# A change to a kernel

A Trainium2 kernel in raw Bass. Each change is traced through the code before it is run; then its result is given, and at the end why.

## The inputs

From the reference program:

~~~python
D_MODEL = 1024
BATCH = 1
SEQ = 512
DEPTH = 1
CHUNK = 64
GMLP_BLOCK = 128
GMLP_WIDTH = D_MODEL
GMLP_GROUPS = 8
GMLP_GROUP_DIM = GMLP_WIDTH // GMLP_GROUPS
MLSTM_HEADS = 4
MLSTM_HEAD_DIM = 256
MLSTM_WIDTH = MLSTM_HEADS * MLSTM_HEAD_DIM
CONV_K = 4
FFN_DIM = 4 * D_MODEL
EPS = 1e-6
OFF_U = 0
OFF_V = OFF_U + GMLP_WIDTH
OFF_Q = OFF_V + GMLP_WIDTH
OFF_K = OFF_Q + MLSTM_WIDTH
OFF_MV = OFF_K + MLSTM_WIDTH
OFF_O = OFF_MV + MLSTM_WIDTH
OFF_I = OFF_O + MLSTM_WIDTH
OFF_F = OFF_I + MLSTM_HEADS
OFF_GA = OFF_F + MLSTM_HEADS
OFF_GB = OFF_GA + D_MODEL
IN_COLS = OFF_GB + D_MODEL
_first_inputs = first_inputs
_narrow_inputs = first_inputs
DEPTH_2 = 2
HEAD_DIM = 64
A_HEADS = 4
DILATED_PATTERNS = ((128, 1), (512, 4), (2048, 16))
WIN_BLOCK = 64
B_HEADS = 8
MLA_Q_LORA = 384
MLA_KV_LORA = 256
MLA_NOPE = 64
MLA_ROPE = 32
MLA_V = 64
ROPE_THETA = 10000.0
C_HEADS = 4
DIFF_QK = 32
DIFF_V = 64
D_FF = 2816
QUERY_BLOCK = 128
NEG_INF = -1e30
def setup_inputs(seed=0):
    out = dict(first_inputs(seed))
    for name, value in second_inputs(seed + 1).items():
        if name != "x":
            out[name + "_2"] = value
    return out
def setup_inputs(seed=0):
    import zlib
    import numpy as np
    out = dict(_drawn_inputs(seed))
    spreads = {}
    factors = {'conv_b': 6.487,
     'ffn1_norm_2': 8.0,
     'mix_norm_2': 8.0,
     'mla_q_norm_2': 8.0,
     'mla_w_uq_2': 5.788,
     'mla_kv_norm_2': 8.0,
     'diff_lambda_q1_2': 8.0,
     'diff_lambda_k1_2': 8.0,
     'diff_lambda_q2_2': 8.0,
     'diff_lambda_k2_2': 8.0,
     'diff_head_norm_2': 41.789,
     'ffn2_norm_2': 8.0,
     'final_norm_2': 8.061}
    for name, (base, spread) in spreads.items():
        noise = np.random.default_rng([zlib.crc32(name.encode()), seed]).standard_normal(out[name].shape)
        drawn = base * np.exp(spread * noise) if base else spread * noise
        out[name] = __import__('jax').numpy.asarray(drawn.astype(out[name].dtype))
    for name, factor in factors.items():
        out[name] = (out[name] * factor).astype(out[name].dtype)
    return out
~~~

## The kernel

This version passes the check below. Parts that the changes do not touch are left out, as marked.

~~~python
import math
from contextlib import ExitStack
import numpy as np
import concourse.bass as bass
from concourse import mybir
F32 = mybir.dt.float32
I32 = mybir.dt.int32
ACT = mybir.ActivationFunctionType
ALU = mybir.AluOpType
AX_X = mybir.AxisListType.X
P = 128
S = 512
ST = S // P
D = 1024
# ... lines 15 to 51 left out
TILES_1 = [("v", 8), ("mix", 8), ("mv", 8), ("cell", 16)]
# ... lines 53 to 55 left out
LAYER_CHUNKS = sum(n for _, n in CHUNKS_2)
LAYER_TILES = sum(n for _, n in TILES_2)
assert LAYER_CHUNKS % RING == 0 and LAYER_TILES % BANKS == 0
SHAPES = {"uq": (3, 9, 6, 6)}
# ... lines 60 to 68 left out
FIRST_PAIRS = sum(n for _, n in FIRST_PRODUCTS)
# ... lines 70 to 76 left out
    for layer in range(LAYERS):
# ... lines 78 to 80 left out
    for name, layer, n, groups in phases:
# ... lines 82 to 87 left out
SEVENS, SEVEN_CHUNKS = seven_order()
SEVEN_AT = {x: n for n, x in enumerate(SEVENS)}
SEVEN_CHUNK_AT = {x[:3]: n for n, x in enumerate(SEVEN_CHUNKS)}
def half_turns():
    halves = []
    for n, (name, _, pair) in enumerate(SEVENS):
# ... lines 94 to 107 left out
SQUARES = {x: sum(n for _, n in SQUARE_COUNTS[:at]) for at, (x, _) in enumerate(SQUARE_COUNTS)}
# ... lines 109 to 115 left out
def tile_places():
    found, counts, at = {}, {}, 0
    for name, n in TILES_1 + TILES_2:
        for _ in range(n):
            t = counts.get(name, 0)
            found[name, t] = at
            counts[name] = t + 1
            at += 1
    return found
TILE_AT = tile_places()
H_ORDER = [0, 4, 1, 5, 2, 6, 3, 7]
COLS_1 = [("b_ada", 48), ("norm1", 8), ("conv_w", 64), ("conv_b", 16), ("ln_g", 8),
          ("ln_b", 8), ("hn_g", 8), ("norm2", 8), ("final1", 8), ("final2", 8), ("inv_freq", 1),
          ("sin_sign", 1), ("q_a", 2), ("q_c", 2)]
COL1 = starts(COLS_1, [])
N_COLS_1 = sum(n for _, n in COLS_1)
COLS_2 = [("ffn_a", 8), ("mix", 8), ("qn", 3), ("kvn", 2), ("ffn_b", 8), ("head", 1), ("neg_lam", 1)]
COL2 = starts(COLS_2, [])
N_COLS_2 = sum(n for _, n in COLS_2)
# ... lines 135 to 145 stand in the diff
    kind, g = ATT_GROUPS[n // ST]
    return kind, g, n % ST
OUT_SUMS_AT = [-3, -2, 3, 5]
WINDOW_AT = [0, 1, 2, 3, 0, 1, 2, 0]
A_STEPS = [n for n in range(ATT_STEPS) if step(n)[0] == "A"]
def pair_ending(n):
    if 0 <= n < ATT_STEPS and n % ST == ST - 1 and ATT_GROUPS[n // ST] in MIX_TILE:
# ... lines 153 to 159 stand in the diff
        found[key] = (len(found), engine, reads[engine])
        reads[engine] += 1
    for layer in range(LAYERS):
        for n in range(ATT_STEPS + 7):
            if 0 <= n - 3 < ATT_STEPS:
# ... lines 165 to 174 stand in the diff
    return MIX_ORDER[j] - 6 if j is not None and MIX_ORDER[j] > 5 else None
TURN = turn_uses()
TURN_BANKS = (4, 5, 7)
TURN_READS = {at: (engine, n) for at, engine, n in TURN.values()}
Q_IN, KV_IN, PE_IN, QC_IN, KC_IN, QA_IN, KA_IN = 0, 3, 5, 6, 8, 10, 12
def build(nc: bass.Bass, A: dict, out: bass.AP):
    with ExitStack() as ctx:
        names = {}
        def sb(name, shape, dtype=F32):
            return ctx.enter_context(nc.sbuf_tensor(name, shape, dtype))
        def sem(name):
            if name not in names:
                names[name] = ctx.enter_context(nc.semaphore(name))
            return names[name]
        h = sb("h", [P, DT, S])
# ... lines 190 to 197 left out
        ps = ctx.enter_context(nc.psum_tensor("ps", [P, 8, S], F32))
        ident, swap, ones = consts[:, IDENT, :], consts[:, SWAP, :], consts[:, ONES, :]
        def part(at, tiles, width=S):
            return arena[:, at:at + tiles * width].rearrange("p (t s) -> p t s", t=tiles)
        merged = part(0, 8)
        qf = part(4096, 8)
        kf = part(8192, 8)
        mv = part(12288, 4, D)
        so = part(16384, 8)
        tmp = part(20480, 4)
        first_sq = part(4096, 8)
        neg_m = part(22528, 4)
        e_mt = part(24576, 4)
# ... lines 211 to 216 left out
        v_tok = part(4096, 4, D)
        first_v = part(8192, 2, 4 * S)
        gu = kf
        ws_t = part(12288, GROUPS, P)
        bs_row = part(13312, GROUPS, P)
        mix_base = part(14336, GROUPS, P)
        hid1 = part(0, FF_TILES)
# ... lines 224 to 240 left out
        cell_rows = nc.dram_tensor("cell_rows", (HEADS, 2, S), F32, kind="Internal").ap()
        hid2 = part(0, F_TILES)
# ... lines 243 to 245 left out
        square_of = part(27392, 2)
# ... lines 247 to 252 left out
        proj = part(0, 14)
        v_ac = part(7168, ST)
        v_b = part(9216, ST)
        q_b = part(11264, B_HEADS)
        k_b = part(15360, B_HEADS)
        probs = part(19456, 6)
        mixed = [proj[:, 10, :], proj[:, 11, :], proj[:, 12, :], arena[:, 26624:27136], proj[:, 7, :], proj[:, 8, :],
                 proj[:, 13, :], proj[:, 6, :]]
        qr = xn[:, 2:4, :]
        def prob(unit):
            return probs[:, unit % 8, :] if unit % 8 < 6 else qr[:, unit % 2, :]
        def bias_a(n):
            if n == 3:
                return proj[:, Q_IN:Q_IN + 2, :]
            at = (4, 6, 0)[WINDOW_AT[n]]
# ... lines 268 to 273 stand in the diff
        lam_in = sb("lam_in", [P, LAYERS, 4, 32])
        lam_w = sb("lam_w", [P, 32])
        lam_s = sb("lam_s", [P, 4])
        pos_i = arena[:, 28416:28416 + S + ST].bitcast(I32)
        probs_t = [arena[:, at:at + ST * S].rearrange("p (t s) -> p t s", t=ST) for at in (29696, 31744, 0, 22528)]
        minima = sb("minima", [P, 8])
        sums_p = sb("sums_p", [P, 2, 2, ST])
        inv_p = sb("inv_p", [P, 2, 2, ST])
        other = sb("other", [P, 2, 3, ST])
        def sums_of(chunk_number):
            if chunk_number >= FIRST_PAIRS:
                return sums[:, chunk_number % 2, :]
            at = ((16384, 18432) if chunk_number < 8 else (12288, 30720))[chunk_number % 2]
            return arena[:, at:at + 4 * S]
        def summed(chunk_number, product):
            if chunk_number < FIRST_PAIRS:
                return sem("pool_summed"), 4 * chunk_number + "dcbf".index(product) + 1
# ... lines 291 to 304 left out
        def wait(eng, name, value):
            if not (isinstance(value, int) and value <= 0):
                eng.wait_ge(sem(name), value)
# ... lines 308 to 310 left out
        def wait_bank(pe, name, t, it=0, per_it=0, layer=0):
            b, before = bank(name, t, it, per_it, layer)
            wait(pe, f"evacuated{b}", before)
# ... lines 314 to 316 left out
        def evacuated_count(name, t, layer=0):
# ... lines 318 to 321 left out
        def bank_ap(name, t, layer=0):
            return ps[:, TILE_AT[name, t] % BANKS + (BANKS if name in ("mix", "uq", "turn", "uk", "uv") else 0), :]
        def joins(n):
            return sum(1 for m in range(n) if step(m)[0] == "C")
        def turn_bank(key):
            return ps[:, TURN_BANKS[TURN[key][0] % 3], :]
# ... lines 328 to 334 left out
        def wait_turn_read(eng, key):
            _, engine, n = TURN[key]
            eng.wait_ge(sem(f"turns_{engine}"), n + 1)
        def last_turn(layer, j, u):
            return max((k for k in TURN if k[:2] == (layer, "turn") and k[3] == u and pair_of(k[2]) == j),
                       key=lambda k: TURN[k][0])
        def steps(eng, total, per_body, body, peel=0):
            full = total // per_body
            for it in range(full):
                body(it, range(per_body))
            if total % per_body:
                body(full, range(total % per_body))
        def wait_tile(eng, name, u, it=0, layer=0):
            K, upc, total, per = SHAPES[name]
# ... lines 349 to 353 left out
            else:
                mids = [x for x in range(per) if (x * K + K) % upc]
                all_mids = sum(1 for x in range(total) if (x * K + K) % upc)
                eng.wait_ge(sem(f"{name}_tile"), mids.index(u) + 1 + it * len(mids) + layer * all_mids)
        def pe_product(pe, name, moving, layer=0, between=None):
            K, upc, total, per = SHAPES[name]
            per_chunks = per * K // upc
            def body(it, places):
                for u in places:
# ... lines 363 to 375 left out
                    if between is not None:
                        between(it * per + u)
            steps(nc.tensor, total, per, body)
        def pe_token_product(pe, name, half, tile_base, layer=0, between=None):
            for c in range(2):
                wait_chunk(pe, name, 2 * half + c, layer=layer)
            for st in range(ST):
# ... lines 383 to 392 left out
                if between is not None:
                    between(st)
        def wait_token_tile(eng, name, half, st, layer=0, halves=2):
# ... lines 396 to 411 left out
        def act_square(act, q, slot_buf, src, scale=1.0):
            wait(act, "sq_added", q - 1)
            nc.scalar.activation(slot_buf, src, ACT.Square, scale=scale).then_inc(sem("sq_made"), 1)
        def dve_add_square(dve, q, slot_buf, into=None):
            total = ssq[:, :] if into is None else into
            dve.wait_ge(sem("sq_made"), q + 1)
            nc.vector.tensor_tensor(total, total, slot_buf, ALU.add).then_inc(sem("sq_added"), 1)
            dve.drain()
        def pe_busy(bank, n):
            for _ in range(n):
# ... lines 422 to 439 left out
        def _(sp):
            def load_one(name, src, units, total, layer):
                for c in range(total):
                    slot, before = chunk(name, c, 0, 0, layer)
                    wait(sp, f"used{slot}", before)
                    nc.sync.dma_start(ring[:, slot, 0:units * UNIT], src[layer * total + c, :, :])\
                        .then_inc(sem(f"landed{slot}"), 16)
            def load_down(name, src, layer):
                for c in range(3 * DOWN_PAIRS):
                    slot, before = chunk(name, c, 0, 0, layer)
                    cols_c = 4 * len(DOWN_QUADS[c % 3]) * UNIT
                    wait(sp, f"used{slot}", before)
# ... lines 452 to 457 left out
            for name, c in ORDER_1:
# ... lines 459 to 462 left out
                wait(sp, f"used{slot}", before)
# ... lines 464 to 482 left out
        def _(pool):
# ... lines 484 to 516 left out
            for hd in range(HEADS):
                for which, places in enumerate((neg_m, e_mt)):
                    row = cell_rows[hd:hd + 1, which, :].to_broadcast([P, S])
# ... lines 520 to 527 left out
            for hd in range(HEADS):
                total = cell_total(hd)
                for j in range(ST):
                    wait_evacuated(pool, "cell", ST * hd + j)
                wait(pool, "cell_sums", hd - 1)
                nc.gpsimd.tensor_tensor(total, cell_w(hd, 0)[:, P:S], cell_w(hd, 1), ALU.add)
                pool.drain()
                nc.gpsimd.tensor_tensor(total[:, P:S - P], total[:, P:S - P], cell_w(hd, 2), ALU.add)
                pool.drain()
                nc.gpsimd.tensor_tensor(total[:, 2 * P:S - P], total[:, 2 * P:S - P], cell_w(hd, 3), ALU.add)\
                    .then_inc(sem("cell_total"), 1)
            def window(layer, n):
                place = WINDOW_AT[n]
                if n == 3:
                    wait_evacuated(pool, "uq", 5, layer=layer)
                elif place in WINDOW_AT[:n]:
                    last = n - 1 - WINDOW_AT[n - 1::-1].index(place)
                    pool.wait_ge(sem("minima"), UNITS_2 * layer + 2 * A_STEPS[last] + 2)
                nc.gpsimd.dma_start(bias_a(n), A["log_c"][n, :, :, :]).then_inc(sem(f"windows{place}"), 16)
            def bias(layer, n):
                place = WINDOW_AT[n]
                uses = WINDOW_AT.count(place) * layer + WINDOW_AT[:n + 1].count(place)
                pool.wait_ge(sem(f"windows{place}"), 16 * uses)
                every = dist[:, n % ST:n % ST + 1, :].to_broadcast([P, 2, S])
                nc.gpsimd.tensor_tensor(bias_a(n), bias_a(n), every, ALU.add).then_inc(sem("biases"), 1)
# ... lines 553 to 583 left out
        def _(pe):
# ... lines 585 to 592 left out
            def seven(name, layer, pair, groups, operand, ready=None, order="aebdgcf", by_quads=False, plain_first=False, ahead=None,
# ... lines 594 to 597 left out
                if last is not None:
                    homes["f"] = (3, 1)
                opened = set(opened)
                if half_last(number) is not None:
                    pe.wait_ge(sem("pair_taken"), half_last(number) + 1)
                read = ahead(bank0) if ahead is not None else {}
                for n, quads in enumerate(groups):
# ... lines 605 to 607 left out
                    if last is not None and last_chunk:
# ... lines 609 to 617 left out
                    for product, i in places:
                        at, half = homes[product]
                        out_ap = ps[:, bank0 + at, half * HALF:(half + 1) * HALF]
                        place = {"a": 0, "e": 1, "g": 3}.get(product)
                        if place is not None:
                            w = ring[:, slot, place * width + i * UNIT:place * width + (i + 1) * UNIT]
# ... lines 624 to 629 left out
                        if ready is not None:
# ... lines 631 to 636 left out
                        if last_chunk and product == "a" and i == len(quads) - 1:
                            mm.then_inc(sem("pair_a"), 1)
                            if last is not None:
                                pe.wait_ge(sem("first_taken"), number + 1)
                        elif last is not None and last_chunk and product in "bdg" and i == len(quads) - 1:
# ... lines 642 to 675 left out
            for g in range(GROUPS):
                wait_bank(pe, "mix", g)
                pe.wait_ge(sem("v_normed"), ST)
                for nb in range(ST):
                    mm = nc.tensor.matmul(bank_ap("mix", g)[:, nb * P:(nb + 1) * P], v_tok[:, nb, g * P:(g + 1) * P],
                                          ws_t[:, g, :], start=True, stop=True)
                mm.then_inc(sem("mix_tile"), 1)
            for p in range(4):
                if p == 1:
                    for t in range(ST, 2 * ST):
                        wait_evacuated(pe, "mix", t)
# ... lines 687 to 694 left out
            def spread_rows(st):
                if st == 1:
                    pe.wait_ge(sem("rows_ready"), 1)
                    pe.wait_ge(sem("pair_taken"), FIRST_PAIRS)
                    for i in range(ST):
                        mm = nc.tensor.matmul(ps[:, 7, i * HEADS:(i + 1) * HEADS], rows[:, 2, i * P:(i + 1) * P],
                                              ident[0:HEADS, 0:HEADS], start=True, stop=True)
# ... lines 702 to 714 left out
            def cell_values(hd):
                for v in range(VT):
                    wait(pe, "cell_gated", VT * (hd - 1) + v + 1)
# ... lines 718 to 724 left out
                wait(pe, "cell_floor", hd)
# ... lines 726 to 729 left out
            def cell_squares(hd):
                wait(pe, "cell_var_read", hd)
# ... lines 732 to 807 left out
            def out2_operand(product, q):
                low, high = mixed[OUT_ROWS[q]], mixed[OUT_ROWS[q + 4]]
# ... lines 810 to 828 left out
            def end_turn(place, blocks, done=True):
                half, st = place
                at = end_bank(half, st)
                for block in blocks:
                    u = END_TILES[half][block]
                    mm = nc.tensor.transpose(ps[:, at, block * P:(block + 1) * P], xn[:, u, st * P:(st + 1) * P], ident)
# ... lines 835 to 841 left out
            def end_first():
                pe.wait_ge(sem("pair_taken"), len(SEVENS) - 1)
                pe.wait_ge(sem("xg"), DT * 3 * LAYERS + 4)
                for place, _ in END_BANKS[:3]:
                    end_turn(place, range(4))
                pe.wait_ge(sem("sq_added"), end_squares + 6)
                end_sums(ssq, first=True)
            def end_last():
                pe.wait_ge(sem("last_read"), 1)
                pe.wait_ge(sem("xg"), DT * 3 * LAYERS + 6)
                for place, _ in END_BANKS[3:6]:
                    end_turn(place, (0, 1), False)
                pe.wait_ge(sem("sq_made"), end_squares + 7)
                end_sums(square_of[:, 0, :])
                pe.wait_ge(sem("sq_made"), end_squares + 8)
                end_sums(square_of[:, 1, :], last=True).then_inc(sem("nrm_sum"), 1)
                pe.wait_ge(sem("last_gained"), 2)
                for place, _ in END_BANKS[3:6]:
                    end_turn(place, (2, 3))
# ... lines 861 to 887 left out
            for layer in range(LAYERS):
# ... lines 889 to 910 left out
                def token_pair(t):
# ... lines 912 to 921 left out
                    for product in order:
                        at, half = homes[product]
                        out_ap = ps[:, bank0 + at, half * HALF:(half + 1) * HALF].rearrange("p (o s) -> p o s", o=2)
                        place = {"a": 0, "e": 1, "g": 3}.get(product)
                        if product == "d" and t == 0:
                            pe.wait_ge(*summed(1 + min(SEVEN_CHUNK_AT["in_v", layer, c] for c in range(2)), product))
                        for q in range(4):
                            x = up_operand(product, q)[:, t * P:(t + 1) * P]
                            if place is not None:
                                w = ring[:, 0:4:3, place * S + q * UNIT:place * S + (q + 1) * UNIT]
# ... lines 932 to 968 left out
                def scores(n):
                    kind, g, i = step(n)
# ... lines 971 to 976 left out
                    if n > 1:
                        name = "exps" if step(n - 2)[0] == "B" else "minima"
                        pe.wait_ge(sem(name), UNITS_2 * layer + 2 * (n - 2) + 2)
                    if kind == "B" and i == 0 and g == 0:
# ... lines 981 to 984 left out
                    for u in range(2):
                        if kind == "A":
                            r = slice(64 * u, 64 * u + 64)
                            q, k = proj[r, QA_IN + g, qs], proj[r, KA_IN + g, :]
                        elif kind == "C":
                            r = slice(64 * (g % 2) + 32 * u, 64 * (g % 2) + 32 * u + 32)
                            q, k = proj[r, QC_IN + g // 2, qs], proj[r, KC_IN + g // 2, :]
                        else:
                            q, k = q_b[:, 2 * g + u, qs], k_b[:, 2 * g + u, :]
                        mm = nc.tensor.matmul(ps[:, 2 * (n % 2) + u, :], q, k, start=True, stop=True)
                    mm.then_inc(sem("scores"), 1)
                def turn(n):
                    kind, _, i = step(n)
                    for u in ((i % 2,) if kind == "C" else (0, 1)):
                        unit = 2 * n if kind == "C" else 2 * n + u
                        if kind == "C":
                            pe.wait_ge(sem("joined"), 16 * layer + joins(n) + 1)
                        else:
                            pe.wait_ge(sem("exps"), UNITS_2 * layer + unit + 1)
                        wait_turn_bank(pe, (layer, "turn", n, u))
                        for kt in range(ST):
# ... lines 1006 to 1017 stand in the diff
                            elif kind == "C":
# ... lines 1019 to 1034 stand in the diff
                    wait_turn_bank(pe, (layer, "head", c))
                    nc.tensor.matmul(turn_bank((layer, "head", c)), consts[:, HEAD_ONES, :], head_tmp[:, 0, :],
                                     start=True, stop=True).then_inc(sem("turned"), 1)
                for n in range(ATT_STEPS + 7):
                    if n < ATT_STEPS:
# ... lines 1040 to 1049 stand in the diff
                          "aefdcbg" if p == 0 else "aebdgcf", by_quads=p == 0)
                ffn("b", 3 * layer + 2, layer)
            end_last()
        @block.scalar
        def _(act):
            def take_first(number):
                act.wait_ge(sem("pair_a"), number + 1)
                wait(act, "pair_taken", number)
                nc.scalar.activation(gate_of(number)[:, 2, :], ps[:, 4 * half_of(number) + 3, 0:HALF], ACT.Copy)\
                    .then_inc(sem("first_taken"), 1)
            def first_pairs(name, places, function, used=None):
                n = dict(FIRST_PRODUCTS)[name]
                for p in range(n):
                    number = SEVEN_AT[name, 0, p]
                    take_first(number)
                    act.wait_ge(sem("pair_taken"), number + 1)
                    if used is not None:
                        wait(act, used, 2 * p - 2)
# ... lines 1068 to 1115 left out
            for p in range(8):
                take_first(SEVEN_AT["qk", 0, p])
                for t in (2 * p, 2 * p + 1):
                    act.wait_ge(sem("convolved"), t + 1)
                    dst = qf[:, t, :] if t < 8 else kf[:, t - 8, :]
                    nc.scalar.activation(dst, tmp[:, t % 4, :], ACT.Silu).then_inc(sem("qk_silu"), 1)
# ... lines 1122 to 1185 left out
            for p in range(DOWN_PAIRS):
# ... lines 1187 to 1193 left out
                for i, u in enumerate((p, p + 4)):
                    at = SQUARES["a", 0] + 4 * p + 2 * i
                    first, second = (xn[:, 3, :], xn[:, 7, :]) if p < 3 else (square_of[:, 0, :], square_of[:, 1, :])
                    act_square(act, at, first, h[:, u, :])
                    act_square(act, at + 1, second, h[:, u, :], cols[:, COL1["final1"] + u:COL1["final1"] + u + 1])
            def root(name, layer, dst, width, power=-0.5):
                act.wait_ge(sem("row_sum"), ROW_AT[name, layer] + 1)
                nc.scalar.activation(dst, row_bank_ap(name, layer), ACT.Ln, bias=eps_col, scale=1.0 / width)\
                    .then_inc(sem("row_read"), 1)
                act.drain()
                nc.scalar.activation(dst, dst, ACT.Exp, scale=power).then_inc(sem("row_root"), 1)
# ... lines 1205 to 1213 left out
            def ffn(tag, layer, gain):
# ... lines 1215 to 1231 left out
                for p in range(DOWN_PAIRS):
                    take_first(SEVEN_AT["down_" + tag, layer, p])
                    base = SQUARES[("m", layer) if tag == "a" else ("a", layer + 1)]
                    if (tag, layer, p) == ("b", LAYERS - 1, DOWN_PAIRS - 1):
                        for i, u in enumerate((p + 4, p)):
                            act.wait_ge(sem("h_made"), DT * (at + 1) + 2 * p + i + 1)
                            act_square(act, base + 2 * p + i, square_of[:, i, :], h[:, u, :])
# ... lines 1239 to 1241 left out
                    for i, u in enumerate((p, p + 4)):
                        act_square(act, base + 2 * p + i, square_of[:, i, :], h[:, u, :])
# ... lines 1244 to 1246 left out
            for layer in range(LAYERS):
                ffn("a", layer, gain_of("mix", layer))
                def square_in(name, t):
                    act.wait_ge(sem("projected"), 14 * layer + t + 1)
                    q = SQUARES[name, layer] + t - (KV_IN if name == "kv" else Q_IN)
                    act_square(act, q, square_of[:, t % 2, :], proj[:, t, :])
# ... lines 1253 to 1276 left out
                                                    scale=SCALE_B)
                    else:
                        last = nc.scalar.activation(qr[:, t, :], bank_ap("uq", t), ACT.Copy, scale=SCALE_B)
                    last.then_inc(evacuated("uq", t), 1)
                for t in range(4):
                    act.wait_ge(sem("uk_tile"), 4 * layer + t + 1)
                    nc.scalar.activation(k_b[0:64, 2 * t, :], bank_ap("uk", t)[0:64], ACT.Copy)
                    nc.scalar.activation(k_b[64:128, 2 * t + 1, :], bank_ap("uk", t)[64:128], ACT.Copy)\
                        .then_inc(evacuated("uk", t), 1)
                for t in range(ST):
                    if t < ST - 1:
                        act.wait_ge(sem("uv_tile"), 3 * layer + t + 1)
                    else:
                        slot, before = chunk("ukv", 0, 0, 0, layer)
                        act.wait_ge(sem(f"used{slot}"), before + 1)
# ... lines 1292 to 1306 stand in the diff
                def turned(n):
                    kind, g, i = step(n)
# ... lines 1309 to 1315 stand in the diff
                    wait_turned(act, (layer, "norm", j))
                    wait(act, "mixed", 8 * layer + j - 1)
                    nc.scalar.activation(spread_inv[:, j % 2, :], turn_bank((layer, "norm", j)), ACT.Copy)\
                        .then_inc(sem("turns_act"), 1)
                def head_square(c):
                    act.wait_ge(sem("mixed"), 8 * layer + MIX_ORDER.index(6 + c) + 1)
                    nc.scalar.activation(head_tmp[:, 0, :], mixed[6 + c], ACT.Square).then_inc(sem("head_sq"), 1)
                def head_root(c):
                    wait_turned(act, (layer, "head", c))
                    nc.scalar.activation(head_tmp[:, 1, :], turn_bank((layer, "head", c)), ACT.Ln, bias=eps_col,
                                         scale=1.0 / 64).then_inc(sem("turns_act"), 1)
                    act.drain()
                    nc.scalar.activation(head_tmp[:, 1, :], head_tmp[:, 1, :], ACT.Exp, scale=-0.5)\
                        .then_inc(sem("head_root"), 1)
                for n in range(ATT_STEPS + 8):
                    if n < ATT_STEPS:
# ... lines 1332 to 1343 stand in the diff
                    gained((p, p + 4), gain_of("ffn_b", layer))
                    for i, u in enumerate((p, p + 4)):
                        act_square(act, SQUARES["b", layer] + 2 * p + i, square_of[:, i, :], h[:, u, :])
                ffn("b", layer, gain_of("ffn_a", layer + 1) if layer + 1 < LAYERS
                    else lambda u: cols[:, COL1["final2"] + u:COL1["final2"] + u + 1])
            act_norm(act, N_LAST)
            act.drain()
            for n, (place, engine) in enumerate(END_BANKS):
                if engine == "act":
                    act.wait_ge(sem("end_turned"), n + 1)
                    nc.scalar.activation(end_row(*place), ps[:, end_bank(*place), :], ACT.Copy,
                                         scale=nrm[:, 2, place[1]:place[1] + 1]).then_inc(sem("result_act"), 1)
        @block.vector
        def _(dve):
            nc.vector.memset(ssq[:, :], 0.0)
# ... lines 1359 to 1383 left out
            def wait_used(chunk_number):
                name, layer, c, _ = SEVEN_CHUNKS[chunk_number]
                slot, before = chunk(name, c, 0, 0, layer)
                dve.wait_ge(sem(f"used{slot}"), before + 1)
            def two(ap):
                return ap.rearrange("p (o s) -> p o s", o=1).to_broadcast([P, 2, HALF])
# ... lines 1390 to 1436 left out
            def take_first_pair(name, p):
                wait(dve, "first_read", 2 * min(SEVEN_AT[name, 0, p], 16))
# ... lines 1439 to 1505 left out
            for layer in range(LAYERS):
                at = N_COLS_1 + layer * N_COLS_2
                neg, head = at + COL2["neg_lam"], at + COL2["head"]
# ... lines 1509 to 1513 left out
                nc.vector.tensor_scalar(cols[:, head:head + 1], cols[:, head:head + 1], 1.0 - LAMBDA_INIT[layer],
# ... lines 1515 to 1524 left out
            nc.vector.reciprocal(nrm[:, 1, :], nrm[:, 0, :]).then_inc(sem("v_var"), 1)
# ... lines 1526 to 1531 left out
            for g in range(GROUPS):
                dve.wait_ge(sem("mix_tile"), g + 1)
                base = mix_base[:, g:g + 1, :].to_broadcast([P, ST, P])
                nc.vector.scalar_tensor_tensor(merged[:, g, :].rearrange("p (b t) -> p b t", b=ST),
                                               bank_ap("mix", g).rearrange("p (b t) -> p b t", b=ST),
                                               cols[:, COL1["ln_g"] + g:COL1["ln_g"] + g + 1], base,
                                               ALU.mult, ALU.add).then_inc(evacuated("mix", g), 1)
# ... lines 1539 to 1561 left out
            def convolve(t, made):
                wait(dve, "qk_silu", t - 3)
# ... lines 1564 to 1615 left out
            def cell_out(hd):
# ... lines 1617 to 1629 left out
                nc.vector.reciprocal(e_mt[:, hd, :], e_mt[:, hd, :]).then_inc(sem("cell_recip"), 1)
# ... lines 1631 to 1709 left out
            for p in range(DOWN_PAIRS):
# ... lines 1711 to 1719 left out
                if last:
# ... lines 1721 to 1723 left out
                    for dst, x, y in ((t1, b12, b11), (t3, b22, b12), (t2, b22, t1), (t4, b21, t2)):
                        nc.vector.tensor_tensor(dst, x, y, ALU.subtract).then_inc(sem("xg0_sums"), 1)
                        dve.drain()
                    next_sums(c + len(FF_QUADS) + 1)
                for i in range(2):
                    at = SQUARES["a", 0] + 4 * p + 2 * i
                    first, second = (xn[:, 3, :], xn[:, 7, :]) if p < 3 else (square_of[:, 0, :], square_of[:, 1, :])
# ... lines 1731 to 1761 left out
            pos_r, turns = square_of[:, 0, :], square_of[:, 1, :]
# ... lines 1763 to 1809 left out
            def ffn(tag, layer, idx):
# ... lines 1811 to 1847 left out
                for p in range(DOWN_PAIRS):
# ... lines 1849 to 1864 left out
                    for i in range(2):
                        dve_add_square(dve, base + 2 * p + i, square_of[:, i, :])
            for layer in range(LAYERS):
                now[0] = layer
                ffn("a", layer, 3 * layer + 1)
                def rope(dst, count, bank, temp):
                    dve.wait_ge(sem("swapped"), count)
                    nc.vector.tensor_tensor(temp, ps[:, bank, :], sin_t, ALU.mult)
                    nc.vector.tensor_tensor(dst, dst, cos_t, ALU.mult)
                    dve.drain()
                    return nc.vector.tensor_tensor(dst, dst, temp, ALU.add)
                def add_in(name, t):
                    q = SQUARES[name, layer] + t - (KV_IN if name == "kv" else Q_IN)
                    dve_add_square(dve, q, square_of[:, t % 2, :])
                for p in range(IN_PAIRS):
# ... lines 1880 to 1882 left out
                    elif p == 5:
                        rope(proj[:, PE_IN, :], 3 * layer + 1, 4 * half_of(number) + 3, square_of[:, 0, :])\
# ... lines 1885 to 1887 left out
                    if p == 0:
                        wait_root("m")
                        for st in range(ST):
                            at = nc.vector.tensor_tensor_reduce(rq[:, 0:P], rs[:, st * P:(st + 1) * P], ident, 1.0, 0.0,
# ... lines 1892 to 1894 left out
                    for t, made in ((2 * p, first_tile()), (2 * p + 1, up_w[:, 0, :])):
                        by = {QC_IN: ("q_c", 0), QC_IN + 1: ("q_c", 1), QA_IN: ("q_a", 0), QA_IN + 1: ("q_a", 1)}.get(t)
                        by = cols[:, COL1[by[0]] + by[1]:COL1[by[0]] + by[1] + 1] if by is not None else 1.0
# ... lines 1898 to 1928 left out
                for t in range(2):
                    b = BANKS + bank("turn", t, 0, 0, layer)[0]
                    rope(qr[:, t, :], 3 * layer + 2 + t, b, square_of[:, t, :]).then_inc(evacuated("turn", t), 1)
                def least(n):
                    kind, g, i = step(n)
                    dve.wait_ge(sem("scores"), ATT_STEPS * layer + n + 1)
                    if n == 3:
                        dve.wait_ge(sem("q_placed"), 16 * B_HEADS * (layer + 1))
                    for u in range(2):
                        unit = 2 * n + u
                        src, out_min = ps[:, 2 * (n % 2) + u, :], minima[:, unit % 8:unit % 8 + 1]
                        if kind == "A":
                            a = A_STEPS.index(n)
                            dve.wait_ge(sem("biases"), 2 * ST * layer + a + 1)
                            last = nc.vector.tensor_tensor_reduce(prob(unit), src, bias_a(a)[:, u, :],
                                                                  SLOPES[2 * (2 * g + u)], 3.0e38, ALU.add, ALU.min, out_min)
                        elif kind == "C":
                            last = nc.vector.tensor_tensor_reduce(prob(unit), src, dist[:, i, :],
                                                                  SLOPES[2 * g + 1], 3.0e38, ALU.add, ALU.min, out_min)
                        else:
                            last = nc.vector.tensor_reduce(out_min, src, AX_X, ALU.max, negate=True)
                        last.then_inc(sem("minima"), 1)
# ... lines 1951 to 1957 stand in the diff
                    nc.vector.scalar_tensor_tensor(by, one, col("neg_lam"), inv, ALU.mult, ALU.mult)
                    dve.drain()
                    first, second = prob(2 * n), prob(2 * n + 1)
# ... lines 1961 to 1973 stand in the diff
                    dve.wait_ge(sem("weighed"), 8 * layer + j + 1)
                    wait_turn_read(dve, (layer, "norm", j))
                    nc.vector.tensor_tensor(mixed[MIX_ORDER[j]], ps[:, 6, :], spread_inv[:, j % 2, :], ALU.mult)\
                        .then_inc(sem("mixed"), 1)
                def out_sums(q):
                    low, high = mixed[OUT_ROWS[q]], mixed[OUT_ROWS[q + 4]]
                    b11, b12, b21, b22 = (t[:, half:half + HALF] for t in (low, high) for half in (0, HALF))
                    t3, t2, t4 = (out_t(j, q) for j in range(3))
                    dve.drain()
                    nc.vector.tensor_tensor(t3, b22, b12, ALU.subtract)
                    dve.drain()
                    nc.vector.tensor_tensor(b12, b12, b11, ALU.subtract)
                    dve.drain()
                    nc.vector.tensor_tensor(t2, b22, b12, ALU.subtract)
                    dve.drain()
                    nc.vector.tensor_tensor(t4, b21, t2, ALU.subtract).then_inc(sem("out_sums"), 1)
                def head_norm(c):
                    dve.wait_ge(sem("head_root"), 2 * layer + c + 1)
                    nc.vector.scalar_tensor_tensor(mixed[6 + c], mixed[6 + c], col("head"),
                                                   head_tmp[:, 1, :], ALU.mult, ALU.mult).then_inc(sem("heads_normed"), 1)
# ... lines 1994 to 2009 stand in the diff
                        next_sums(SEVEN_CHUNK_AT["out2", layer, (n - ATT_STEPS) // 3 - 1])
                dve.drain()
                out0 = SEVEN_CHUNK_AT["out2", layer, 0]
                for p in range(DOWN_PAIRS):
                    take_pair_of_tiles(SEVEN_AT["out2", layer, p])
                    dve.drain()
                    made = gate_out[:, 0:2, :].rearrange("p o s -> p (o s)")
                    nc.vector.tensor_tensor(h[:, p, :], h[:, p, :], made, ALU.add).then_inc(sem("h_mixed"), 1)
                    nc.vector.tensor_tensor(h[:, p + 4, :], h[:, p + 4, :], up_w[:, 0, :], ALU.add)\
                        .then_inc(sem("h_mixed"), 1)
                    if p < DOWN_PAIRS - 1:
                        next_sums(out0 + p + 2)
                    quad_sums(3 * layer + 2, p)
                    if p == DOWN_PAIRS - 1:
                        next_sums(out0 + p + 2)
                    for i in range(2):
                        dve_add_square(dve, SQUARES["b", layer] + 2 * p + i, square_of[:, i, :])
# ... lines 2027 to 2030 left out
            nc.vector.reciprocal(nrm[:, 1, :], nrm[:, 0, :]).then_inc(sem("nrm_recip"), 1)
            dve.wait_ge(sem("nrm_root"), N_LAST + 1)
            for n, (place, engine) in enumerate(END_BANKS):
                if engine == "dve":
                    dve.wait_ge(sem("end_turned"), n + 1)
                    nc.vector.tensor_scalar(end_row(*place), ps[:, end_bank(*place), :], nrm[:, 2, place[1]:place[1] + 1], None,
# ... lines 2037 to 2039 left out
def units(w, order, upc):
    K = w.shape[0] // P
    w = w[:, order].reshape(K, P, -1, P).transpose(2, 0, 1, 3).reshape(-1, upc, P, P)
    return np.ascontiguousarray(w.transpose(0, 2, 1, 3).reshape(-1, P, upc * P))
def quads(w, pairs, groups):
    K = w.shape[0] // P
# ... lines 2046 to 2051 left out
def wide(w):
    K = w.shape[0] // P
    return np.ascontiguousarray(w.reshape(K // 4, 4, P, S).transpose(0, 2, 1, 3).reshape(-1, P, 4 * S))
def lay_out(x):
    f = {k: np.asarray(v) for k, v in x.items()}
    A = {}
    A["x"] = np.ascontiguousarray(f["x"][0].T.reshape(DT, P, S).transpose(1, 0, 2))
    w_in = f["w_in"][0]
    every = np.arange(D)
# ... lines 2061 to 2063 left out
    A["w_u"] = quads(w_in[:, every], [(2 * p, 2 * p + 1) for p in range(4)], UP_QUADS)
    A["w_qk"] = quads(w_in[:, 2 * D + np.arange(2 * D)], [(2 * p, 2 * p + 1) for p in range(8)], UP_QUADS)
    A["w_mv"] = np.concatenate([wide(w_in[:, 4 * D + n * S:4 * D + (n + 1) * S]) for n in range(2)])
    A["w_o"] = quads(w_in[:, 5 * D + every], [(2 * p, 2 * p + 1) for p in range(4)], UP_QUADS)
    A["w_ga"] = quads(w_in[:, 6 * D + 8 + every], [(2 * p, 2 * p + 1) for p in range(4)], UP_QUADS)
    A["w_gb"] = quads(w_in[:, 7 * D + 8 + every], [(2 * p, 2 * p + 1) for p in range(4)], UP_QUADS)
# ... lines 2070 to 2074 left out
    A["w_out1"] = units(f["w_out"][0], every, 16)
# ... lines 2076 to 2081 left out
        for layer in range(LAYERS):
# ... lines 2083 to 2097 left out
    for layer in range(LAYERS):
# ... lines 2099 to 2121 left out
    for layer in range(LAYERS):
# ... lines 2123 to 2139 left out
    count = sum(((off % d == 0) & (off // d <= w // 2 // d)).astype(int) for w, d in WINDOW_PATTERNS)
# ... lines 2141 to 2144 left out
def kernel(**inputs):
# ... lines 2146 to 2149 left out
    aps = {name: nc.dram_tensor(f"in_{name}", a.shape, mybir.dt.from_np(a.dtype), kind="ExternalInput").ap()
           for name, a in arrays.items()}
    out = nc.dram_tensor("out_t", (P, DT, S), F32, kind="ExternalOutput").ap()
# ... lines 2153 to 2160 left out
~~~

## The check

Each version is built for the chip and then run in the instruction-level simulator with its race detector on. The run must end, and the outputs must be finite and agree with the reference within bounds. A version can fail by a data race, a semaphore race, a deadlock, NaN or inf, wrong values, a read of memory that it has not written, or a refusal by the build. The simulator fills memory that was never written with NaN and refuses most reads of bytes that still belong to an earlier tile.

## Change 1, to the kernel above

~~~diff
--- before.py
+++ after.py
@@ -135,11 +135,12 @@
 N_COLS = N_COLS_1 + LAYERS * N_COLS_2
 IDENT, SWAP, ONES, MEAN256, HEAD_ONES = range(5)
 N_CONSTS = 5
-ATT_GROUPS = [("A", 0), ("B", 0), ("A", 1), ("C", 0), ("C", 1), ("B", 1), ("C", 2), ("C", 3), ("B", 2), ("B", 3)]
+ATT_GROUPS = [("A", 0), ("C", 0), ("B", 0), ("C", 1), ("A", 1), ("C", 2), ("B", 1), ("C", 3), ("B", 2), ("B", 3)]
 ATT_STEPS = ST * len(ATT_GROUPS)
 MIX_TILE = {("A", 0): 0, ("A", 1): 1, ("B", 0): 2, ("B", 1): 3, ("B", 2): 4, ("B", 3): 5, ("C", 1): 6, ("C", 3): 7}
 PAIRS = [g for g in ATT_GROUPS if g in MIX_TILE]
 MIX_ORDER = [MIX_TILE[g] for g in PAIRS]
+PAIR_SETS = [0, 0, 1, 0, 1, 0, 0, 1]
 OUT_ROWS = [0, 1, 3, 4, 2, 6, 7, 5]
 UNITS_2 = 2 * ATT_STEPS
 def step(n):
@@ -153,7 +154,10 @@
         return PAIRS.index(ATT_GROUPS[n // ST])
     return None
 def pair_of(n):
-    return sum(1 for m in range(n) if pair_ending(m) is not None)
+    kind, g, _ = step(n)
+    return PAIRS.index((kind, g | 1) if kind == "C" else (kind, g))
+def set_of(n):
+    return PAIR_SETS[pair_of(n)]
 def turn_uses():
     found, reads = {}, {"act": 0, "dve": 0}
     def use(key, engine):
@@ -165,10 +169,10 @@
                 kind, _, i = step(n - 3)
                 for u in ((i % 2,) if kind == "C" else (0, 1)):
                     use((layer, "turn", n - 3, u), ("act", "dve")[u])
-            if pair_ending(n - 4) is not None:
-                use((layer, "norm", pair_ending(n - 4)), "act")
-            if head_pair(n - 7) is not None:
-                use((layer, "head", head_pair(n - 7)), "act")
+            if pair_ending(n - 5) is not None:
+                use((layer, "norm", pair_ending(n - 5)), "act")
+            if head_pair(n - 8) is not None:
+                use((layer, "head", head_pair(n - 8)), "act")
     return found
 def head_pair(n):
     j = pair_ending(n)
@@ -268,6 +272,7 @@
             return xn[:, at:at + 2, :]
         head_tmp = xn[:, 4:6, :]
         spread_inv = proj[:, 4:6, :]
+        inv_wide = square_of
         dist = part(24576, ST)
         cos_t = arena[:, 28672:29184]
         sin_t = arena[:, 29184:29696]
@@ -1006,12 +1011,13 @@
                             mm = nc.tensor.transpose(turn_bank((layer, "turn", n, u))[:, kt * P:(kt + 1) * P],
                                                      prob(unit)[:, kt * P:(kt + 1) * P], ident)
                         mm.then_inc(sem("turned"), 1)
-                def weigh(j):
+                def weigh(j, part):
                     kind, g = PAIRS[j]
-                    wait(pe, "mixed", 8 * layer + j)
-                    for u in range(2):
-                        wait_turn_read(pe, last_turn(layer, j, u))
-                    for kt in range(ST):
+                    if part == 0:
+                        wait(pe, "mixed", 8 * layer + j)
+                        for u in range(2):
+                            wait_turn_read(pe, last_turn(layer, j, u))
+                    for kt in (2 * part, 2 * part + 1):
                         for u in range(2):
                             if kind == "A":
                                 v = v_ac[:, kt, 64 * (2 * g + u):64 * (2 * g + u) + 64]
@@ -1019,16 +1025,16 @@
                                 v = v_ac[:, kt, 256 + 64 * (g - 1 + u):256 + 64 * (g - 1 + u) + 64]
                             else:
                                 v = v_b[:, kt, 64 * (2 * g + u):64 * (2 * g + u) + 64]
-                            mm = nc.tensor.matmul(ps[64 * u:64 * u + 64, 6, :], v, probs_t[2 * (j % 2) + u][:, kt, :],
+                            mm = nc.tensor.matmul(ps[64 * u:64 * u + 64, 6, :], v, probs_t[2 * PAIR_SETS[j] + u][:, kt, :],
                                                   start=(kt == 0), stop=(kt == ST - 1))
+                    if part == 0:
+                        return
                     mm.then_inc(sem("weighed"), 1)
                     pe.wait_ge(sem("inverted"), 8 * layer + j + 1)
                     wait_turn_bank(pe, (layer, "norm", j))
                     for i in range(ST):
-                        for u in range(2):
-                            mm = nc.tensor.matmul(turn_bank((layer, "norm", j))[64 * u:64 * u + 64, i * P:(i + 1) * P],
-                                                  inv_p[:, j % 2, u, i:i + 1].to_broadcast([P, 64]), ident,
-                                                  start=True, stop=True)
+                        mm = nc.tensor.transpose(turn_bank((layer, "norm", j))[:, i * P:(i + 1) * P],
+                                                 inv_wide[:, j % 2, i * P:(i + 1) * P], ident)
                     mm.then_inc(sem("turned"), 1)
                 def head_sums(c):
                     pe.wait_ge(sem("head_sq"), 2 * layer + c + 1)
@@ -1040,10 +1046,11 @@
                         scores(n)
                     if 0 <= n - 3 < ATT_STEPS:
                         turn(n - 3)
-                    if pair_ending(n - 4) is not None:
-                        weigh(pair_ending(n - 4))
-                    if head_pair(n - 7) is not None:
-                        head_sums(head_pair(n - 7))
+                    for part in range(2):
+                        if pair_ending(n - 4 - part) is not None:
+                            weigh(pair_ending(n - 4 - part), part)
+                    if head_pair(n - 8) is not None:
+                        head_sums(head_pair(n - 8))
                 for p in range(DOWN_PAIRS):
                     seven("out2", layer, p, UP_QUADS, out2_operand,
                           (lambda product, quad: (sem("out_sums"), 4 * layer + quad + 1)) if p == 0 else None,
@@ -1292,15 +1299,15 @@
                     nc.scalar.activation(v_b[:, t, :], bank_ap("uv", t), ACT.Copy).then_inc(evacuated("uv", t), 1)
                 def exps(n):
                     kind, g, i = step(n)
-                    j = pair_of(n)
+                    place = set_of(n)
                     for u in range(2):
                         unit = 2 * n + u
                         act.wait_ge(sem("minima"), UNITS_2 * layer + unit + 1)
                         dst = prob(unit)
                         if kind == "C":
-                            total = sums_p[:, j % 2, g % 2, i:i + 1] if u == 0 else other[:, g % 2, 0, i:i + 1]
+                            total = sums_p[:, place, g % 2, i:i + 1] if u == 0 else other[:, g % 2, 0, i:i + 1]
                         else:
-                            total = sums_p[:, j % 2, u, i:i + 1]
+                            total = sums_p[:, place, u, i:i + 1]
                         nc.scalar.activation(dst, ps[:, 2 * (n % 2) + u, :] if kind == "B" else dst, ACT.Exp,
                                              bias=minima[:, unit % 8:unit % 8 + 1], scale=1.0 if kind == "B" else -1.0,
                                              accum_out=total).then_inc(sem("exps"), 1)
@@ -1309,7 +1316,7 @@
                     if kind == "C" and i % 2:
                         return
                     wait_turned(act, (layer, "turn", n, 0))
-                    dst = probs_t[2 * (pair_of(n) % 2) + (g % 2 if kind == "C" else 0)][:, :, i * P:(i + 1) * P]
+                    dst = probs_t[2 * (set_of(n)) + (g % 2 if kind == "C" else 0)][:, :, i * P:(i + 1) * P]
                     nc.scalar.activation(dst, turn_bank((layer, "turn", n, 0)).rearrange("p (t s) -> p t s", t=ST), ACT.Copy)\
                         .then_inc(sem("turns_act"), 1)
                 def spread(j):
@@ -1332,12 +1339,12 @@
                         exps(n)
                     if 0 <= n - 3 < ATT_STEPS:
                         turned(n - 3)
-                    if pair_ending(n - 4) is not None:
-                        spread(pair_ending(n - 4))
-                    if head_pair(n - 6) is not None:
-                        head_square(head_pair(n - 6))
+                    if pair_ending(n - 5) is not None:
+                        spread(pair_ending(n - 5))
                     if head_pair(n - 7) is not None:
-                        head_root(head_pair(n - 7))
+                        head_square(head_pair(n - 7))
+                    if head_pair(n - 8) is not None:
+                        head_root(head_pair(n - 8))
                 for p in range(DOWN_PAIRS):
                     take_first(SEVEN_AT["out2", layer, p])
                     act.wait_ge(sem("h_mixed"), 8 * layer + 2 * p + 2)
@@ -1951,7 +1958,7 @@
                 def join(n):
                     _, g, i = step(n)
                     dve.wait_ge(sem("exps"), UNITS_2 * layer + 2 * n + 2)
-                    one = sums_p[:, pair_of(n) % 2, g % 2, i:i + 1]
+                    one = sums_p[:, set_of(n), g % 2, i:i + 1]
                     total, inv, by = (other[:, g % 2, x, i:i + 1] for x in range(3))
                     nc.vector.reciprocal(inv, total)
                     dve.drain()
@@ -1961,13 +1968,17 @@
                     nc.vector.scalar_tensor_tensor(first, second, by, first, ALU.mult, ALU.add).then_inc(sem("joined"), 1)
                 def invert(j, n):
                     dve.wait_ge(sem("exps"), UNITS_2 * layer + 2 * n + 2)
-                    nc.vector.reciprocal(inv_p[:, j % 2, :, :], sums_p[:, j % 2, :, :]).then_inc(sem("inverted"), 1)
+                    nc.vector.reciprocal(inv_p[:, j % 2, :, :], sums_p[:, PAIR_SETS[j], :, :])
+                    dve.drain()
+                    every = inv_p[:, j % 2, :, :].rearrange("p u (i o) -> p i u o", o=1).to_broadcast([P, ST, 2, 64])
+                    wide_to = inv_wide[:, j % 2, :].rearrange("p (i u w) -> p i u w", i=ST, u=2)
+                    nc.vector.tensor_copy(wide_to, every).then_inc(sem("inverted"), 1)
                 def turned(n):
                     kind, g, i = step(n)
                     if kind == "C" and i % 2 == 0:
                         return
                     wait_turned(dve, (layer, "turn", n, 1))
-                    dst = probs_t[2 * (pair_of(n) % 2) + (g % 2 if kind == "C" else 1)][:, :, i * P:(i + 1) * P]
+                    dst = probs_t[2 * (set_of(n)) + (g % 2 if kind == "C" else 1)][:, :, i * P:(i + 1) * P]
                     nc.vector.tensor_copy(dst, turn_bank((layer, "turn", n, 1)).rearrange("p (t s) -> p t s", t=ST))\
                         .then_inc(sem("turns_dve"), 1)
                 def mix(j):
@@ -1994,16 +2005,16 @@
                 for n in range(ATT_STEPS + 9):
                     if n < ATT_STEPS:
                         least(n)
-                    if 0 <= n - 1 < ATT_STEPS and step(n - 1)[0] == "C":
-                        join(n - 1)
+                    if 0 <= n - 2 < ATT_STEPS and step(n - 2)[0] == "C":
+                        join(n - 2)
                     if pair_ending(n - 1) is not None:
                         invert(pair_ending(n - 1), n - 1)
                     if 0 <= n - 3 < ATT_STEPS:
                         turned(n - 3)
-                    if pair_ending(n - 5) is not None:
-                        mix(pair_ending(n - 5))
-                    if head_pair(n - 9) is not None:
-                        head_norm(head_pair(n - 9))
+                    if pair_ending(n - 6) is not None:
+                        mix(pair_ending(n - 6))
+                    if head_pair(n - 10) is not None:
+                        head_norm(head_pair(n - 10))
                     if n - ATT_STEPS in OUT_SUMS_AT:
                         out_sums(OUT_SUMS_AT.index(n - ATT_STEPS))
                     if n - ATT_STEPS in (3, 6):
~~~

### Trace

1. Hunks in order.
 - ATT_GROUPS is reordered, and a list `PAIR_SETS = [0, 0, 1, 0, 1, 0, 0, 1]` is added.
 - `pair_of` now looks up PAIRS, and `set_of` is new.
 - `turn_uses`: norm moves to n-5 and head to n-8 (banks 4, 5, 7 and the turns semaphores).
 - `inv_wide = square_of` is a new alias.
 - `weigh` is split into two parts. It reads `probs_t[2 * PAIR_SETS[j] + u]`, and the spreading matmuls become four transposes of inv_wide.
 - PE loop: weigh at n-4 and n-5, head_sums at n-8.
 - ACT: `exps` and `turned` index sums_p and probs_t by set. spread moves to n-5, head_square to n-7 and head_root to n-8.
 - DVE: join moves to n-2, mix to n-6 and head_norm to n-10. `invert` gains a drain and a broadcast copy.

2. Group numbering. The steps are A0 0-3, C0 4-7, B0 8-11, C1 12-15, A1 16-19, C2 20-23, B1 24-27, C3 28-31, B2 32-35, B3 36-39. PAIRS keeps the groups in MIX_TILE: A0, B0, C1, A1, B1, C3, B2, B3 (j = 0..7). `pair_of` maps C0 to ("C",1), j=2, and C2 to ("C",3), j=5. The sets are therefore A0:0, C0/C1:1, B0:0, A1:0, C2/C3:0, B1:1, B2:0, B3:1. Two direct neighbours share set 0: A1 with C2, and C3 with B2.

3. Turn order. `turn_uses` takes turn n-3, then norm n-5, then head n-8. PE issues turn(n-3), then weigh part 0 (no bank of the ring), part 1 with norm at n-5, then head_sums at n-8. The orders agree. The last norm is at 39+5 = 44, inside `range(ATT_STEPS + 7)` (0..46), and the last head is at 31+8 = 39. The last mix is at 45, inside range 49.

4. Could the delays deadlock? turn(n) at PE trip n+3 waits on `joined`, made at DVE trip n+2 after least(n+2), which needs scores(n+2), issued at PE trip n+2. weigh(j) part 0 waits for mixed count j. With pairs ending at least four steps apart, mix(j-1) stands at DVE trip end(j)+2 or earlier and PE waits at end(j)+4. head_square(0) runs at ACT trip 22, and mix(2) at DVE trip 21 supplies its count of 3. No cycle appears.

5. Does the later join break prob reuse? For C step n, join(n) stands at DVE trip n+2, and prob slots repeat after four steps. least(n+4) follows it on DVE. A B-kind `exps(n+4)` waits for minima of least(n+4), again later. PE's transpose of prob(2n) at trip n+3 precedes scores(n+4), on whose semaphore least(n+4) waits. It closes.

6. inv_wide legality and reuse. The copy writes, for each i, two runs of 64 columns carrying inv for u=0 and u=1. The transpose then places u=0 on output partitions 0-63 and u=1 on 64-127, as the removed matmuls did. The copy follows the reciprocal after `dve.drain()`. For half j%2 of the buffer, invert(7) stands at DVE trip 40, and mix(5) at trip 37 has already waited on `weighed` and the norm turn read, which follow the transposes of j=5. It closes.

7. Do mixed tiles land on live operands? mix(2) writes mixed[6] = proj[13], the key tile of A1, at DVE trip 21. scores(19) is finished by least(19). mix(1) writes proj[12] = KA_IN of A0, finished by then. out_sums(3) at n=45 needs mixed[5], made by mix(7) in the same trip, before it. It closes.

8. Shared sums_p at A1/C2. `exps` writes `sums_p[:, place, ...]`. For A1 step 16, u=0, that is sums_p[:, 0, 0, 0]. For C2 step 20 (g=2, g%2=0, i=0, u=0) `total = sums_p[:, place, g % 2, i:i + 1]` is also sums_p[:, 0, 0, 0]. The reader of the A1 value is invert(3, 19): `nc.vector.reciprocal(inv_p[:, j % 2, :, :], sums_p[:, PAIR_SETS[j], :, :])` at DVE trip 20. Does anything hold ACT's exps(20) back until it is done? exps(20) waits only on `act.wait_ge(sem("minima"), UNITS_2 * layer + unit + 1)`, value 41 for unit 40. least(20) increments minima to 41, and it stands before invert(3, 19) in DVE trip 20. Neither `exps` nor the ACT items ahead of it (trip 19: exps(19), turned(16)) waits on `inverted` 4. So ACT may write sums_p[:, 0, 0, 0] while DVE is still at least(20) u=1, or reading in invert. The Trainium skill states that engines run in parallel and synchronise only through semaphores. This is an unordered write against a read, in layer 0.

9. Shared probs_t at the same place. weigh(3) reads probs_t[0] and probs_t[1] at PE trips 23 (kt 0, 1) and 24 (kt 2, 3). At trip 23 PE issues turn(20) first, and it increments `turned`. ACT's turned(20) waits only for that and then writes `probs_t[2 * (set_of(n)) + (g % 2 ...)]` = probs_t[0], columns 0-127. weigh(3) follows turn(20) on PE, and its reads are not covered by the count ACT waits on. A second race on the same pair of groups.

10. Is an earlier pair affected? A0 to B0, both set 0: invert(0) at DVE trip 4 precedes least(8), on whose minima exps(8) waits. weigh(0) at PE trips 7 and 8 precedes turn(8) at trip 11. B0 to A1: weigh(1) at trips 15 and 16, turn(16) at 19. C1 in set 1 is read at trips 19 and 20, and the next set 1 writer is B1, whose turn(24) is at trip 27. All are ordered, so A1/C2 comes first. C3/B2 repeats it: invert(5, 31) at trip 32 against exps(32), and weigh(5) at 35 and 36 against turned(32) at ACT trip 35.

11. Weighing. The wait structure, the PSUM banks and the new broadcast copy hold up. The set list does not match the order of PAIRS: successive groups A1 and C2 use one set, while the waits give only the separation that two sets provide. The first unordered pair is exps(20) against invert(3) on sums_p; the missing ordering does not depend on timing. Overwritten values could also give wrong numbers, but the detector would meet the race first. The forecast is a data race.

Verdict before the run: it fails with a data race (chance of passing: 3 in 100).

### Result

The version failed with a data race.

~~~text
RaceCondition: Single-core race (core 0)
WRITE(sums_p) without proper synchronization with prior op READ(sums_p) which is DVE instruction #1514, but this WRITE is only synchronized with DVE instructions through #1511.
Prior Instruction I-15287 : DVE Reciprocal wait:S[exps]>=40 out=[dt.float32@inv_p_set+8:[[16, 128], [1, 8]]] in=[dt.float32@sums_p_set:[[16, 128], [1, 8]]] 
Current Instruction I-11369 : ACT Activation wait:S[minima]>=41 out=[dt.float32@arena_set+19456:[[33792, 128], [1, 512]], dt.float32@sums_p_set:[[16, 128], [1, 1]]] in=[dt.float32@arena_set+19456:[[33792, 128], [1, 512]], dt.float32@minima_set:[[8, 128], [1, 1]], -1, 0] func=ActivationFunctionType.Exp  update:S[exps]++1
~~~

## Trying a fix

Step 8 found it: DVE #1514, the Reciprocal after `exps` 40, is `invert(3)`; the ACT write behind `minima` 41 is C2's `exps(20)`, ordered only through DVE #1511. Entries 4 and 5 of `PAIR_SETS`, exchanged, cure steps 8 to 10 together.

~~~diff
--- before.py
+++ after.py
@@ -141,5 +141,5 @@
 PAIRS = [g for g in ATT_GROUPS if g in MIX_TILE]
 MIX_ORDER = [MIX_TILE[g] for g in PAIRS]
-PAIR_SETS = [0, 0, 1, 0, 1, 0, 0, 1]
+PAIR_SETS = [0, 0, 1, 0, 0, 1, 0, 1]
 OUT_ROWS = [0, 1, 3, 4, 2, 6, 7, 5]
 UNITS_2 = 2 * ATT_STEPS
~~~

Set 0 now serves steps 0-3, 8-11, 16-19, 24-27 and 32-35; set 1 serves 4-15, 20-31 and 36-39. Successive uses of a set leave four steps between, so `invert` precedes the next `exps` and both parts of `weigh` precede the next `turn`. B1 and C2/C3 still differ. No buffer or count changes. The remaining risk is a later fault in the delayed steps or the left-out `out_t`, which the first race would have hidden. Chance of passing: 91 in 100.

The patched version passed the check.

The run confirms that the two exchanged entries of `PAIR_SETS` are enough, in every layer simulated; the version was not run on a chip. The patch cures the fault: A1 and C2/C3, and C3 and B2, now use different sets. It adds no wait and gives up no part of the change. The delayed trips and the `inv_wide` copy passed only together, so no hunk is proven alone. The text before the run misstated the spans of set 1: it serves steps 4-7, 12-15, 20-23, 28-31 and 36-39, since B0 at 8-11 and B1 at 24-27 use set 0.

## Why change 1 failed

The deciding rule is that engines run in parallel and are ordered only by semaphores, as the Trainium skill's architecture page states. In DVE's own order `invert(3)` stands after the increment of `minima` to 41, so the write on ACT, whose wait that increment meets, is not held until the read is done.

Before the change `pair_of(n) % 2` alternated along the pairs, so neighbouring pairs never shared a set and a whole pair lay between two uses of one.

A chip has the same unordered read and write, so inverses can be wrong.

The trace in hindsight. Steps 8 and 10 decided it and hold: step 8 foretold the pair of instructions that the run reported, and step 10 showed that A1/C2 comes first.

Step 9's second race was not reached, since the run stopped at the first. It holds by the printed lines, except that its premise that only the turn count is awaited leans on the left-out body of `wait_turned`. Step 10's C3/B2 repeat was likewise not reached. The patched version has neither: C2 and C3 use set 1, B2 set 0.

Step 6 is wrong that `weighed` follows the transposes of `inv_wide`: `weigh` raises it before them. The norm turn read does follow them and is enough, so the step's conclusion stands. Step 6 did not look at other users of `square_of`, several of them left out; the passing run settles that in the simulator.

To carry over. When a reordered schedule takes its buffer set from a hand-written list, map every group, including those that share a pair, to its set. For each two successive uses of the same part of a set, neighbours or not, check that a wait, a chain of waits or an explicit drain holds the next writer until after the last reader.
